# A change to a kernel

A Trainium2 kernel in raw Bass. Each change is traced through the code before it is run; then its result is given, and at the end why.

## The inputs

From the reference program:

~~~python
D_MODEL = 1024
BATCH = 1
SEQ = 256
DEPTH = 2
N_HEADS = 16
N_KV_HEADS = 4
HEAD_DIM = D_MODEL // N_HEADS
GROUP = N_HEADS // N_KV_HEADS
QKV_DIM = (N_HEADS + 2 * N_KV_HEADS) * HEAD_DIM
ROT_DIM = HEAD_DIM // 4
ROPE_THETA = 500000.0
MOBA_BLOCK = 256
MOBA_TOPK = 3
MOBA_QCHUNK = 16
SWA_WINDOW = 128
D_FF = 3584
N_EXPERTS = 8
TOP_K = 2
PLE_DIM = 256
LN_EPS = 1e-5
N_EVEN = (DEPTH + 1) // 2
N_ODD = DEPTH // 2
DN_HEADS = 4
DN_HEAD_DIM = 128
DN_WIDTH = DN_HEADS * DN_HEAD_DIM
DN_CONV = 4
DN_CHUNK = 64
SWA_HEADS = 8
SWA_HEAD_DIM = 64
SWA_WIDTH = SWA_HEADS * SWA_HEAD_DIM
DILATED_CONFIGS = ((128, 1), (512, 4), (2048, 16))
ATTN_BLOCK = 128
ROPE_DIM = SWA_HEAD_DIM // 4
D_MIX = DN_WIDTH + SWA_WIDTH
IN_SPLITS = (3 * DN_WIDTH, DN_WIDTH, DN_HEADS, DN_HEADS, SWA_WIDTH, SWA_WIDTH, SWA_WIDTH)
IN_WIDTH = sum(IN_SPLITS)
D_FF_2 = 2816
FFN_CONV = 3
NORM_EPS = 1e-6
_drawn_inputs = setup_inputs
def setup_inputs(seed=0):
    out = dict(first_inputs(seed))
    for name, value in second_inputs(seed + 1).items():
        if name != "x":
            out[name + "_2"] = value
    return out
def setup_inputs(seed=0):
    import zlib
    import numpy as np
    out = dict(_drawn_inputs(seed))
    spreads = {}
    factors = {'sinks': 5.671, 'post_ffn_norm_2': 3.32}
    for name, (base, spread) in spreads.items():
        noise = np.random.default_rng([zlib.crc32(name.encode()), seed]).standard_normal(out[name].shape)
        drawn = base * np.exp(spread * noise) if base else spread * noise
        out[name] = __import__('jax').numpy.asarray(drawn.astype(out[name].dtype))
    for name, factor in factors.items():
        out[name] = (out[name] * factor).astype(out[name].dtype)
    return out
~~~

## The kernel

This version passes the check below. Parts that the changes do not touch are left out, as marked.

~~~python
from contextlib import ExitStack
import numpy as np
import concourse.bass as bass
from concourse import mybir
F32R = mybir.dt.float32r
F32 = mybir.dt.float32
I32 = mybir.dt.int32
ALU = mybir.AluOpType
ACT = mybir.ActivationFunctionType
AXX = mybir.AxisListType.X
P = 128
S = 256
# ... lines 13 to 16 left out
DH = 64
# ... lines 18 to 22 left out
RAW = 6
# ... lines 24 to 40 left out
def masks():
# ... lines 42 to 45 left out
    def both(rule):
# ... lines 47 to 51 left out
    out[0, :, :384] = both(lambda d: np.where(d >= 0, 0.0, NEG))
    out[1, :, :384] = both(lambda d: np.where((d >= 0) & (d < 128), 0.0, NEG))
    out[2, :, :384] = both(dilated)
# ... lines 55 to 82 left out
    at, cols, n = {}, [], 0
    for name, a in parts.items():
        a = np.asarray(a, dtype=np.float32)
        at[name] = (n, a.shape[1])
# ... lines 87 to 92 left out
class Events:
    def __init__(self, nc, ctx, plan, tag):
        self.nc, self.ctx, self.plan, self.tag = nc, ctx, plan, tag
# ... lines 96 to 111 left out
class Event:
    counts = False
    def __init__(self, events, name, step):
        self.ev, self.name, self.step, self.n = events, events.tag + name, step, 0
        self.sem = events.ctx.enter_context(events.nc.semaphore(self.name)) if step else None
# ... lines 117 to 119 left out
    def mark(self, *key):
        self.n += self.step or 1
        if self.ev.marked is not None:
            self.ev.marked[self] = self.ev.marked.get(self, 0) + (self.step or 1)
            self.ev.plan.in_loop.add((self.name, key))
        self.ev.plan.value[self.name, key] = self.n
        return self.sem, self.step
    def at(self, *key):
        value = self.ev.plan.value
        v = value[self.name, key] if self.ev.plan.counted else value.get((self.name, key), 1)
        if self.counts:
            self.ev.seen = max(self.ev.seen, v + (self.ev.turn is None and (self.name, key) in self.ev.plan.in_loop)
                               * (NE - 1) * self.ev.plan.per.get(self.name, 0))
        if self.ev.turn is not None:
            return self.sem, v + self._turns()
        if (self.name, key) in self.ev.plan.in_loop:
            v += (NE - 1) * self.ev.plan.per.get(self.name, 0)
        return self.sem, v
    def last(self):
        return self.sem, self.n + self._turns()
    def first(self):
        return self.sem, self.step
class Groups(Event):
    counts = True
class Free(Event):
# ... lines 145 to 153 left out
    def mark(self, *key):
        use = 1
        for before, n in self.ev.plan.opens.get(self.name, ()):
            if before < self.ev.seen:
                use = max(use, n)
        self.ev.plan.value[self.name, key] = use
        if self.ev.marked is not None:
            self.ev.plan.in_loop.add((self.name, key))
        return self.sem, 1
def build_program(nc, A, plan, debug=None):
    cst_np, cst_at = constants()
    NC = cst_np.shape[1]
    with ExitStack() as ctx:
        def sb(name, shape, dt=F32):
            return ctx.enter_context(nc.sbuf_tensor(name, shape, dt))
        raw = sb("raw", [P, RAW, UNIT])
        w_hi = sb("w_hi", [P, SPLIT, UNIT], F32R)
        w_lo = sb("w_lo", [P, SPLIT, UNIT], F32R)
        cst = sb("cst", [P, NC])
        X = sb("X", [P, NT, DM])
        R = sb("R", [P, NT, DM])
        x_both = sb("xT", [P, 2, KC, S], F32R)
        xT = [x_both[:, part, :, :] for part in range(2)]
        aT = [sb(f"aT_{part}", [P, KC, S], F32R) for part in ("hi", "lo")]
        hT = [a[:, 0:4, :].rearrange("p (i m) n -> p i m n", m=2) for a in aT]
        hTe = [a[:, 4:8, :].rearrange("p (i m) n -> p i (m n)", m=2) for a in aT]
        xe = [a[:, 0:4, :].rearrange("p c n -> p (c n)").rearrange("p (c n) -> p c n", n=P) for a in xT]
        msk = sb("msk", [P, 1024])
        vec = sb("vec", [P, VSLOTS, DM])
        small = sb("small", [P, 704])
        pos_i = sb("pos_i", [P, NT], I32)
        flag_i = sb("flag_i", [P, 1], I32)
        ARENA = 10240
        arena = sb("arena", [P, ARENA])
        def carve(start, shapes):
            out, at = {}, start
            for name, shape in shapes:
                n = int(np.prod(shape))
                ap = arena[:, at:at + n]
                if len(shape) > 1:
                    letters = "abcd"[:len(shape)]
                    ap = ap.rearrange("p (" + " ".join(letters) + ") -> p " + " ".join(letters),
                                      **{c: s for c, s in zip(letters[1:], shape[1:])})
                out[name] = ap
                at += n
            assert at <= ARENA, at
            return out
        att = carve(0, [("qn", (NT, 1536)), ("kd", (NT, 4, 2, DH)), ("qT", (8, S)), ("kT", (4, S)),
                        ("pt", (2, 384)), ("tmp", (4, 20, 8)), ("pr", (2, 2, ROW))])
        qk2 = vec
        Rf = R[:, :, :].rearrange("p t d -> p (t d)")
        att["s"] = Rf[:, 0:4 * ROW].rearrange("p (i e n) -> p i e n", i=2, e=2)
        att["sg"] = Rf.rearrange("p (a n) -> p a n", n=512)
        dn = carve(0, [("cv", (12, S)), ("z", (NT, 512)), ("gB", (N_DN, P)), ("bB", (N_DN, P)),
                       ("gam", (N_DN, P)), ("kb", (DN_H, S)), ("DT", (N_DN, P)), ("Xl", (N_DN, P))])
        diag = R[:, 0, 0:NT * P].rearrange("p (t n) -> p t n", n=P)
        dn["vb"] = Rf[:, 0:1024].rearrange("p (a n) -> p a n", n=P)
        dn["kbg"] = Rf[:, 1024:1536].rearrange("p (a n) -> p a n", n=P)
        dn["kdec"] = Rf[:, 1536:2048].rearrange("p (a n) -> p a n", n=P)
        dn["LT"] = dn["kb"].rearrange("p a b -> p (a b)").rearrange("p (a n) -> p a n", n=P)
        dn["D"] = dn["gam"]
        dn["AT"] = dn["gB"]
        dn["qk"] = dn["bB"]
        dn["u"] = dn["LT"]
        dn["wT"] = dn["Xl"][:, 0:DN_H, :]
        dn["state"] = dn["Xl"][:, DN_H:, :]
        dn["vn"] = dn["kdec"]
        dn["o"] = dn["D"]
        dn["sqk"] = dn["gam"].rearrange("p a b -> p (a b)").rearrange("p (h n) -> p h n", n=S)
        dn["sqq"] = dn["Xl"].rearrange("p a b -> p (a b)").rearrange("p (h n) -> p h n", n=S)
        dn["baT"] = dn["DT"].rearrange("p a b -> p (a b)")[0:16, 0:S]
        local_qT, local_kT = [arena[:, a:a + 4 * S].rearrange("p (h n) -> p h n", n=S) for a in (1536, 4096)]
        local_tmp = arena[:, 1024:1536].rearrange("p (a b c) -> p a b c", a=4, b=16)
        ffn = carve(0, [("sg", (2, 2, S)), ("cbg", (2, 2, S)), ("cbv", (2, 2, S)), ("gg", (2, 2, S)), ("h", (2, 2, S)),
                        ("sum", (2, 2, S)), ("cor", (2, 2, S))])
        moe = carve(0, [("sel", (NT, P)), ("lgT", (S,)), ("more", (NT, NE, NE)), ("even", (NT, NE, NE)), ("sg", (2, 512)),
                        ("h", (2, 512)), ("ye", (DM,)), ("xt", (DM,)), ("y", (2, NT, DM))])
        xg = nc.dram_tensor("x_by_expert", [(NE + 1) * S, DM], F32, kind="Internal").ap()
        yg = nc.dram_tensor("y_by_expert", [(NE + 1) * S, DM], F32, kind="Internal").ap()
        def blocks_of(a, first):
            return a[first * S:(first + NE) * S, :].rearrange("(e r) d -> e r d", r=S)
        xg_next, yg_before, yg_own = blocks_of(xg, 1), blocks_of(yg, 0), blocks_of(yg, 1)
        turned_in = carve(0, [("w", (4, 4, P))])["w"]
# ... lines 237 to 243 stand in the diff
        ident, ones = C("ident"), C("ones")
        used = [0]
        def sm(*shape):
            n = int(np.prod(shape))
            ap = small[:, used[0]:used[0] + n]
            used[0] += n
            if len(shape) > 1:
                letters = "abcd"[:len(shape)]
                ap = ap.rearrange("p (" + " ".join(letters) + ") -> p " + " ".join(letters),
                                  **{c: s for c, s in zip(letters[1:], shape[1:])})
            return ap
        cos1, sin1 = sm(NT, 8), sm(NT, 8)
        ang, red, rnd = sm(NT, 8), sm(NT, 8), sm(NT, 8)
        pos_f = sm(NT)
        sinks = sm(NHEAD)
        nmax, rsum, rden = sm(2, 2, 2), sm(2, 2, 2), sm(2, 2, 2)
        sums, nmean, ssd, sd, rstd = sm(NT, 2), sm(NT), sm(NT), sm(NT), sm(NT)
        ss = sm(NT, DN_H)
        lg, place8, slot8 = sm(NT, NE), sm(NT, NE), sm(NT, NE)
        hot, hot2 = sm(NT, 2, NE), sm(NT, 2, NE)
        top2, row2, ends = sm(NT, 2), sm(NT, 2), sm(2, NT)
        w1, w2, swap, wlo, whi = sm(NT), sm(NT), sm(NT), sm(NT), sm(NT)
        memb, posx = sm(NT, NE), sm(NT, NE)
        pcol = sm(NT)
        flag_f = sm(1)
        tick = sm(9)
        spare = sm(1)
        ba, beta, sp1, sp2, gl = sm(NT, 8), sm(NT, DN_H), sm(NT, DN_H), sm(NT, DN_H), sm(NT, DN_H)
        eb = sm(NT, 8)
        ssk, rk, brk = sm(NT, DN_H), sm(NT, DN_H), sm(NT, DN_H)
        ssq, rq, rq2 = sm(NT, DN_H), sm(NT, DN_H), sm(NT, DN_H)
        alog, dtb = sm(2, DN_H), sm(2, DN_H)
        ngc, expg, kdsc, bexp = sm(NT, DN_H), sm(NT, DN_H), sm(DN_H), sm(DN_H)
        rn8 = sm(NT, DN_H)
        nsink = sm(NHEAD)
        x_rows = sb("x_rows", [P, 2 * NT], I32)
        y_rows = sb("y_rows", [P, 2 * NT], I32)
        wr = sb("wr", [P, KC, NE])
        wba = sb("wba", [P, 2, KC, 8])
        wr_s = [sb(f"wr_{part}", [P, KC, NE], F32R) for part in ("hi", "lo")]
        wba_s = sb("wba_hi_lo", [P, 2, KC, 16], F32R)
        cw = sb("cw", [P, 2, 12, 4])
        fcw = sb("fcw", [P, 44, 4])
        prew = sb("prew", [P, 2, 2, KC])
        onorm = sb("onorm", [P, P])
        def events(tag):
            ev = Events(nc, ctx, plan, tag)
            class E:
                pass
            E.ev = ev
            E.groups = Groups(ev, "groups", 1)
            E.free = [Free(ev, f"free{b}", 1) for b in range(8)]
            E.dve = ev.new("dve_step")
            E.act = ev.new("act_step")
            E.loaded = [ev.new(f"loaded{s}", 16) for s in range(RAW)]
            E.hi = ev.new("hi_ready")
            E.lo = ev.new("lo_ready")
            E.put = ev.new("ye_stored", 16)
            return E
        M = events("")
        V = events("ovf_")
        for event in V.free + [V.groups]:
            event.n = 1
        ev = M.ev
        x_ready = ev.new("x_ready")
        params = ev.new("params_loaded", 16)
        consts = ev.new("consts_loaded", 16)
        vecs = [ev.new(f"vec_loaded{s}", 16) for s in range(VSLOTS)]
        vec_used = ev.new("vec_used")
        mask_in = ev.new("mask_loaded", 16)
        first_x = [ev.new(f"x_turned_loaded{n}", 16) for n in range(len(PIECES))]
        first_w = [ev.new(f"first_units_loaded{n}", 16) for n in range(len(PIECES) + 1)]
        first_hi, first_lo, zeros_ready = ev.new("first_units_high"), ev.new("first_units_low"), ev.new("zeros_ready")
        xs_ready = ev.new("xT_split")
        wsmall = ev.new("small_weights_split")
        stored = ev.new("stored", 16)
        probs, roped, exped = ev.new("probs"), ev.new("roped"), ev.new("exped")
        stats, rooted, prenorm, hidden = ev.new("stats"), ev.new("rooted"), ev.new("prenorm"), ev.new("hidden")
        meaned, x_half = ev.new("meaned"), ev.new("x_half_ready")
        member, decided, flag_done = ev.new("member"), ev.new("decided"), ev.new("flag_done")
# ... lines 324 to 331 left out
        def turn_before(event, *key):
            sem, v = event.at(*key)
            return sem, v - plan.per.get(event.name, 0)
# ... lines 335 to 373 left out
        TURN = len(EXPERT)
# ... lines 375 to 385 left out
        after = expert_base + NE * TURN
# ... lines 387 to 394 left out
        def wait_loaded(E, eng, i):
# ... lines 396 to 398 left out
            eng.wait_ge(E.loaded[slot].sem, n)
# ... lines 400 to 413 left out
        def split_hi(E, ac, i):
            src = wait_loaded(E, ac, i)
            back = i - SPLIT - (1 if any(i - SPLIT <= w < i for w in whole) else 0)
            if E is V and i < SPLIT:
                ac.wait_ge(E.groups.sem, 1 + E.ev.turn * plan.per.get("ovf_groups", 0))
            elif back >= 0:
                ac.wait_ge(*reader(E, back))
            nc.scalar.copy(w_hi[:, place(i), :], src).then_inc(*E.hi.mark("unit", i))
# ... lines 422 to 441 left out
        block = ctx.enter_context(nc.Block())
        @block.sync
        def _(sp):
            def overflow_loads():
                sp.wait_ge(*flag_done.at())
                r = sp.value_load(flag_i[0:1, 0:1], min_val=0, max_val=1)
                with sp.If(r > 0):
# ... lines 449 to 452 left out
                    with sp.Fori(0, NE) as e:
                        with V.ev.loop(e):
                            sp.wait_ge(V.groups.sem, e * plan.per.get("ovf_groups", 0) + 1)
# ... lines 456 to 477 left out
            for key, arr, idx in stream_order():
                if key == ("experts",):
                    with sp.Fori(0, NE) as e:
                        with ev.loop(e):
                            for j, (ekey, earr, eidx) in enumerate(EXPERT):
# ... lines 483 to 491 left out
                                sem, v = M.lo.at("unit", expert_base + (j - RAW) % TURN)
                                sp.wait_ge(sem, v - plan.per.get("lo_ready", 0) if j < RAW else v)
# ... lines 494 to 621 left out
        def _(pe):
            def open_bank(E, b):
                before, n = E.free[b].opened(E.groups)
                if before:
                    pe.wait_ge(E.free[b].sem, n)
                return bank[b]
# ... lines 628 to 646 left out
            def keep_warm(n, b, tile=None):
                if M.free[b].n:
                    pe.wait_ge(M.free[b].sem, M.free[b].n)
# ... lines 650 to 654 left out
            def idle_products(b, *widths):
                pe.wait_ge(M.free[b].sem, M.free[b].n)
# ... lines 657 to 673 left out
                if t:
                    released(M, unit_at[key], *last)
            def first_parts():
                for n, (i, a, b) in enumerate(PIECES):
                    key = ("qkv", 0, 4 + i)
                    pe.wait_ge(*xs_ready.at("first", n))
                    pe.wait_ge(*(M.lo.at("unit", i) if n in LAST_PIECE else first_lo.at(n)))
                    for t in range(NT):
                        o = open_bank(M, 4 + t) if n == 0 else bank[4 + t]
                        for kc in range(a, b):
                            cols = slice((kc % 4) * 512, (kc % 4 + 1) * 512)
                            mm = mm3(o[:, :], [x[:, kc, t * P:(t + 1) * P] for x in xT], [w_hi[:, i, cols], w_lo[:, i, cols]],
                                     kc == 0, kc == KC - 1)
                        last = ("qkv", 0, 2, t) if i else ("unit",) + key
                        if n in LAST_PIECE and (i or t):
                            mm.then_inc(*M.groups.mark(*last))
                    if n in LAST_PIECE:
                        released(M, unit_at[key], *last)
            def third_part(t):
                key = ("qkv", 0, 0)
                o = open_bank(M, t)
                if t == 0:
                    pe.wait_ge(*first_lo.at(len(PIECES)))
                for kc in range(4):
                    if kc == 2:
                        unit(M, pe, key)
                    cols = slice(kc * 512, (kc + 1) * 512)
                    mm = mm3(o[:, :], [x[:, kc, t * P:(t + 1) * P] for x in xT], [w_hi[:, 2, cols], w_lo[:, 2, cols]], kc == 0, False)
                if t:
                    mm.then_inc(*M.groups.mark("unit", *key))
                    released(M, unit_at[key], "unit", *key)
            def features(L, s, stage=None):
                for i in range(2):
                    key = ("gu", L, s, i)
                    if stage:
                        for t in range(NT):
                            tile_ready(stage, t, (i,))
                    u = unit(M, pe, key)
                    for half in range(2):
                        for m in range(2):
                            b = 4 + 2 * half + m
                            o = open_bank(M, b) if i == 0 else bank[b]
                            both = o[:, :].rearrange("p (a n) -> p a n", a=2)
                            for kc in range(4 * i, 4 * i + 4):
                                c0 = (kc % 4) * 512 + half * 256 + m * P
                                nc.tensor.matmul(both, u[0][:, c0:c0 + P], x_both[:, :, kc, :], start=(kc == 0), stop=False,
                                                 skip_group_check=True)
                                mm = nc.tensor.matmul(o[:, S:2 * S], u[1][:, c0:c0 + P], xT[0][:, kc, :], start=False,
                                                      stop=(kc == KC - 1), skip_group_check=True)
                        if i == 1:
                            mm.then_inc(*M.groups.mark("gu", L, s, half))
                    name = ("gu", L, s, 1) if i else ("unit", "gu", L, s, 0)
                    if i == 0:
                        mm.then_inc(*M.groups.mark(*name))
                    released(M, unit_at[key], *name)
            def features_in(o, key_a, key_b, cols, name_a, names_b, units=range(2)):
                for i, key in ((i, (key_a, key_b)[i]) for i in units):
                    u = unit(M, pe, key)
                    for half in range(2):
                        for m in range(2):
                            for kc in range(4 * i, 4 * i + 4):
                                c0 = (kc % 4) * 512 + cols(half, m)
                                mm = mm3(o[half][:, m * S:(m + 1) * S], [w[:, c0:c0 + P] for w in u],
                                         [a[:, kc, :] for a in xT], kc == 0 and m == 0, kc == KC - 1, lone=False)
                        if i == 1:
                            mm.then_inc(*M.groups.mark(*names_b[half]))
                    if i == 0:
                        mm.then_inc(*M.groups.mark(*name_a))
                        released(M, unit_at[key], *name_a)
                    else:
                        released(M, unit_at[key], *names_b[1])
            def scores(L, p, kc, qT=att["qT"], kT=att["kT"]):
                b = 4 * (1 - p % 2)
                o = [open_bank(M, b + e) for e in range(2)]
                for t in range(NT):
                    for e in range(2):
                        q = qT[DH * e:DH * (e + 1), p, t * P:(t + 1) * P]
                        k = kT[DH * e:DH * (e + 1), kc, 0:(t + 1) * P]
                        mm = nc.tensor.matmul(o[e][:, t * P:(2 * t + 1) * P], q, k, start=True, stop=True)
                        if t == 1:
                            mm.then_inc(*M.groups.mark("sc", L, 2 * p + e))
            def turn_probs(L, p):
                pe.wait_ge(*probs.at(L, p))
                for e in range(2):
                    o = open_bank(M, 6 + e)
# ... lines 759 to 770 stand in the diff
                                          start=False, stop=True)
                mm.then_inc(*M.groups.mark("pv", L, p))
            def turn_heads(L, key, srcs, ready, banks):
                for t in range(NT):
                    pe.wait_ge(*ready(t))
                    o = open_bank(M, banks + t)
                    for c in range(4):
                        mm = nc.tensor.transpose(o[:, c * P:(c + 1) * P], srcs(t, c), ident)
                    mm.then_inc(*M.groups.mark("qkT", L, t, key))
            def turned_heads(L, key, banks):
                for t in range(NT):
                    pe.wait_ge(*M.free[banks + t].at("qkT", L, t, key))
            def out_ready(L, pairs):
                for p in pairs:
                    pe.wait_ge(*M.free[2 + p % 2].at("pv", L, p))
            def mixer(L):
                def keys(t, c):
                    return att["kd"][:, t, c, :, :].rearrange("p a b -> p (a b)")
                def queries(g):
                    return lambda t, c: att["qn"][:, t, (4 * g + c) * P:(4 * g + c + 1) * P]
                stage = (L, "in")
                if L == 0:
                    first_parts()
                else:
                    tile_ready(stage, 0, (0,))
                    part("qkv", L, "qkv", 2, xT, 4, 0, 0)
                    turn_tile(stage, 1, lambda t: x_ready.at(L - 1, "ple", t))
                    tile_ready(stage, 0, (1,))
                    part("qkv", L, "qkv", 2, xT, 4, 1, 0)
                    for i in range(2):
                        tile_ready(stage, 1, (i,))
                        part("qkv", L, "qkv", 2, xT, 4, i, 1)
                for i in range(2):
                    for t in range(NT):
                        if L == 0 and i == 0:
                            third_part(t)
                        else:
                            part("qkv", L, "qkv", 0, xT, 0, i, t)
                if L == 0:
                    pe.wait_ge(*consts.at())
                turn_heads(L, "k", keys, lambda t: roped.at(L, t, NHEAD), 6)
                part("qkv", L, "qkv", 1, xT, 2, 0, 0)
                part("qkv", L, "qkv", 1, xT, 2, 0, 1)
                turn_heads(L, 0, queries(0), lambda t: roped.at(L, t, 0), 6)
                part("qkv", L, "qkv", 1, xT, 2, 1, 0)
                turned_heads(L, "k", 6)
                turned_heads(L, 0, 6)
                scores(L, 0, 0)
                scores(L, 1, 0)
                part("qkv", L, "qkv", 1, xT, 2, 1, 1)
                for i in range(2, 11):
                    if i == 4:
                        turned_heads(L, 1, 2)
                    if i < 8:
                        scores(L, i, i // 2)
                    if i < 10:
                        turn_probs(L, i - 2)
                    if i == 2:
                        turn_heads(L, 1, queries(1), lambda t: roped.at(L, t, 8), 2)
                    if i >= 3:
                        values(L, i - 3)
                    if i >= 8 and i < 10:
                        if i == 8:
                            out_ready(L, range(4))
                        part("wo", L, "wo", 0, aT, 0, 0, i - 8)
                out_projection(L, range(4, 8))
            def out_projection(L, late):
                part("wo", L, "wo", 1, aT, 2, 0, 0)
                if L < 2:
                    part("wo", L, "wo", 1, aT, 2, 0, 1)
                out_ready(L, late)
                part("wo", L, "wo", 0, aT, 0, 1, 0)
                part("wo", L, "wo", 1, aT, 2, 1, 0)
                if L >= 2:
                    part("wo", L, "wo", 1, aT, 2, 0, 1)
                part("wo", L, "wo", 0, aT, 0, 1, 1)
                part("wo", L, "wo", 1, aT, 2, 1, 1)
            def local_attention(L):
                def both(t, c):
                    return qk2[:, t, c * P:(c + 1) * P]
                part("in", L, "in", 6, xT, 2, 0, 1)
                turn_heads(L, 0, both, lambda t: roped.at(L, t, 0), 4)
                turn_heads(L, "k", lambda t, c: both(t, 4 + c), lambda t: roped.at(L, t, 8), 6)
# ... lines 854 to 925 left out
                nc.tensor.matmul(o[:, 0:NE], C("before"), memb[:, 0, :], start=True, stop=True)
                nc.tensor.matmul(o[:, NE:2 * NE], ones, memb[:, 0, :], start=True, stop=False)
                nc.tensor.matmul(o[:, NE:2 * NE], C("before"), memb[:, 1, :], start=False, stop=True)
# ... lines 929 to 1194 left out
                    pe.wait_ge(*zeros_ready.at())
                    keep_warm(WARM_START, 6, arena[:, 0:512])
                mixer(L)
                turn_tile((L, "mix"), 0, lambda t: x_ready.at(L, "mix", t))
                keep_warm(WARM_LN, 6)
                turn_tile((L, "mix"), 1, lambda t: x_ready.at(L, "mix", t), half=lambda t: x_half.at(L, "mix", t))
                idle_products(3, 256)
                if L == 0:
                    dense_ffn(0)
                else:
                    router()
                    gather(M, "moe", "first")
                    idle_products(7, 512, 512)
                    pe.wait_ge(*flag_done.at())
                    r = pe.value_load(flag_i[0:1, 0:1], min_val=0, max_val=1)
                    gathered(M, "moe", "first")
                    with pe.Fori(0, NE) as e:
                        with ev.loop(e):
                            experts(M, "moe", expert_base)
                    with pe.If(r > 0):
                        with pe.Fori(0, NE) as e:
                            with V.ev.loop(e):
                                experts(V, "ovf", 0)
                        for h in range(2):
                            pe.wait_ge(*V.free[h].at("ovf", "ye", h))
                        pe.wait_ge(*V.lo.at("again", SPLIT - 1))
                        for i in range(after, after + RAW):
                            pe.wait_ge(*V.loaded[i % RAW].at("again"))
                embedding_gate(L)
            for L in range(2, 4):
                def enter(which, t):
                    turn_tile((L, which), t, lambda t: prenorm.at(L, which, t), True)
                def gate_part(i, t):
                    tile_ready((L, "in"), t, (i,))
                    part("in", L, "in", 3, xT, 4, i, t)
                enter("in", 0)
                idle_products(7, 512, 512)
                gate_part(0, 0)
                if L == 3:
                    idle_products(7, 512, 256)
                enter("in", 1)
                gate_part(1, 0)
                gate_part(0, 1)
                gate_part(1, 1)
                delta(L)
                local_attention(L)
                enter("mix", 0)
                keep_warm(WARM_RMS, turn_bank((L, "mix"), 1, 0))
                enter("mix", 1)
                idle_products(3, 512, 256)
                dense_ffn(L)
        @block.scalar
        def _(ac):
            def wait_self(E=M):
                ac.wait_ge(*E.act.last())
            def walk(*key):
                ahead(M, split_hi, ac, key)
            def copy_T(stage, L, t):
                for g in range(2):
                    b = turn_bank(stage, t, g)
                    if L < 2:
                        ac.wait_ge(*M.groups.at("tx", stage, t, g))
                        src = bank[b][:, :].rearrange("p (c n) -> p c n", n=P)
                    else:
                        ac.wait_ge(*M.free[b].at("xT", stage, t, g))
                        src = turned_in[:, 2 * t + g, :, :]
                    nc.scalar.copy(xT[0][:, 4 * g:4 * g + 4, t * P:(t + 1) * P], src) \
                        .then_inc(*M.act.mark("xT", stage, t, g))
            def block_out(name, L, n, b0, dst, scale=1.0, tiles=range(NT)):
                for t in tiles:
                    ac.wait_ge(*M.groups.at(name, L, n, t))
                    nc.scalar.activation(dst[:, t, :], bank[b0 + t][:, :], ACT.Copy, scale=scale) \
                        .then_inc(*M.free[b0 + t].mark(name, L, n, t))
            def copy_heads(L, key, banks, dst):
                for t in range(NT):
                    ac.wait_ge(*M.groups.at("qkT", L, t, key))
                    nc.scalar.copy(dst[:, :, t * P:(t + 1) * P], bank[banks + t][:, :].rearrange("p (c n) -> p c n", n=P)) \
                        .then_inc(*M.free[banks + t].mark("qkT", L, t, key))
            def exps(L, p):
                i = p % 2
# ... lines 1275 to 1281 stand in the diff
                        ins = nc.scalar.activation(att["pr"][:, i, e, cols], att["s"][:, i, e, cols], ACT.Exp,
# ... lines 1283 to 1293 stand in the diff
            def mixer(L):
                def block(n, b0, tiles=range(NT)):
                    block_out("qkv", L, n, b0, att["qn"][:, :, n * 512:(n + 1) * 512], DH ** -0.5 if n < 2 else 1.0, tiles)
                if L:
                    walk("qkv", L, 4)
                block(2, 4)
                walk("qkv", L, 5)
                walk("qkv", L, 0)
                block(0, 0)
                copy_heads(L, "k", 6, att["kT"])
                walk("qkv", L, 1)
                copy_heads(L, 0, 6, att["qT"][:, 0:4, :])
                walk("qkv", L, 2)
                nc.scalar.activation(spare, C("rms_eps"), ACT.Exp)
                block(1, 2, (0,))
                exps(L, 0)
                block(1, 2, (1,))
                exps(L, 1)
                for i in range(2, 12):
                    if i >= 4:
                        heads_out(L, i - 4, 0)
                    if i < 10:
                        turned(L, i - 2)
                    if i == 2:
                        copy_heads(L, 1, 2, att["qT"][:, 4:8, :])
                    if i == 8:
                        walk("qkv", L, 3)
                    if i < 8:
                        exps(L, i)
            def local_attention(L):
                copy_heads(L, 0, 4, local_qT)
                copy_heads(L, "k", 6, local_kT)
                for t in range(NT):
                    ac.wait_ge(*M.groups.at("oT", L, t))
                    nc.scalar.copy(aT[0][:, 0:4, t * P:(t + 1) * P], bank[t][:, :].rearrange("p (c n) -> p c n", n=P)) \
                        .then_inc(*M.act.mark("oT", L, t))
                walk("in", L, 12)
                block_out("in", L, 6, 2, att["qn"][:, :, 1024:1536], tiles=(0,))
                exps(L, 0)
                exps(L, 1)
                block_out("in", L, 6, 2, att["qn"][:, :, 1024:1536], tiles=(1,))
                for i in range(2, 8):
                    if i >= 4:
                        heads_out(L, i - 4, 4)
                    if 2 <= i < 6:
                        turned(L, i - 2)
                    if i < 4:
                        exps(L, i)
                    if i == 4:
                        walk("in", L, 13)
            def want_root():
                nc.scalar.activation(spare, C("rms_eps"), ACT.Sqrt)
            def root(L, which, t, src, scale, eps):
                ac.wait_ge(*stats.at(L, which, t))
                nc.scalar.activation(sd[:, t:t + 1], src, ACT.Sqrt, bias=eps, scale=scale).then_inc(*rooted.mark(L, which, t))
            def norm_root(L, which, t):
                ac.wait_ge(*meaned.at(L, which, t))
                space = moe_junk if (L, which) == (1, "ffn") else junk
                nc.scalar.activation(space[:, t, :], R[:, t, :], ACT.Square, bias=nmean[:, t:t + 1], accum_out=ssd[:, t:t + 1]) \
                    .then_inc(*M.act.mark("var", L, which, t))
                ac.wait_ge(*M.act.at("var", L, which, t))
                nc.scalar.activation(sd[:, t:t + 1], ssd[:, t:t + 1], ACT.Sqrt, bias=C("ln_eps"), scale=1.0 / DM) \
                    .then_inc(*rooted.mark(L, which, t))
            def squares_of(L, which, t, ready):
                wait_self()
                ac.wait_ge(*ready)
                nc.scalar.activation(junk[:, t, :], X[:, t, :], ACT.Square, accum_out=ss[:, t, 0:1]).then_inc(*M.act.mark("ss", L, which, t))
            def sum_squares(L, which, t, ready):
                squares_of(L, which, t, ready)
                root_of(L, which, t)
            def root_of(L, which, t):
                ac.wait_ge(*M.act.at("ss", L, which, t))
                nc.scalar.activation(sd[:, t:t + 1], ss[:, t, 0:1], ACT.Sqrt, bias=C("rms_eps"), scale=1.0 / DM) \
                    .then_inc(*rooted.mark(L, which, t))
            def half_squares(L, which, t, halves):
                wait_self()
                for name, th, nb, b, key in halves:
                    if th == t:
                        ac.wait_ge(*M.groups.at(name, L, *key))
                        nc.scalar.activation(junk[:, t, nb * 512:(nb + 1) * 512], bank[b][:, :], ACT.Square,
                                             accum_out=ss[:, t, nb:nb + 1]).then_inc(*M.act.mark("sq", L, which, nb, t))
                root(L, which, t, ss[:, t, 0:1], 1.0 / DM, C("rms_eps"))
            def corrections(L, s, half):
# ... lines 1377 to 1380 left out
                for m in range(2):
                    ins = nc.scalar.copy(ffn["cor"][:, half, m, :], bank[4 + 2 * half + m][:, S:2 * S])
# ... lines 1383 to 1432 left out
            def gathered(E, tag, which):
                for g in range(2):
                    ac.wait_ge(*E.groups.at(tag, which, "ga", g))
                    nc.scalar.copy(xe[0][:, 4 * g:4 * g + 4, :], bank[2 + g][:, :].rearrange("p (c n) -> p c n", n=P)) \
                        .then_inc(*E.act.mark(tag, which, "xe", g))
            def experts(E, tag, base):
# ... lines 1439 to 1457 left out
                def turned(f):
# ... lines 1459 to 1461 left out
                    nc.scalar.copy(hTe[0][:, f % 2, :], bank[2 + f % 2][:, :]).then_inc(*E.act.mark(tag, "hTe", f))
# ... lines 1463 to 1477 left out
                for h in range(2):
                    nc.scalar.copy(moe["ye"][:, h * 512:(h + 1) * 512], bank[h][:, :]).then_inc(*E.free[h].mark(tag, "ye", h))
                walk("dn", EXP_STEPS - 1, 1)
            def delta(L):
# ... lines 1482 to 1501 left out
                nc.scalar.copy(dn["baT"], bank[6][0:16, 0:S]).then_inc(*M.free[6].mark("ba", L))
# ... lines 1503 to 1548 left out
                for n in range(1, LEVELS):
                    if n == LEVELS - 1:
                        block_out("in", L, 5, 6, qk2[:, :, 512:1024])
                    for t in range(NT):
                        mine = slice(t * DN_H, (t + 1) * DN_H)
                        ac.wait_ge(*M.groups.at("lv", L, n, "X", t))
                        nc.scalar.copy(dn["Xl"][:, mine, :], bank[t][:, :].rearrange("p (h n) -> p h n", n=P)) \
                            .then_inc(*M.free[t].mark("lv", L, n, "X", t))
                        if n > 1:
                            ac.wait_ge(*M.groups.at("lv", L, n - 1, "DT", t))
                            nc.scalar.copy(dn["DT"][:, mine, :], bank[4 + t][:, :].rearrange("p (h n) -> p h n", n=P)) \
# ... lines 1560 to 1564 left out
                nc.scalar.copy(dn["u"][:, 0:DN_H, :].rearrange("p a b -> p (a b)"), bank[0][:, :]).then_inc(*M.free[0].mark("u", L, 0))
                ac.wait_ge(*M.groups.at("u", L, 1))
                nc.scalar.copy(dn["u"][:, DN_H:, :].rearrange("p a b -> p (a b)"), bank[1][:, :]).then_inc(*M.free[1].mark("u", L, 1))
                ac.wait_ge(*M.groups.at("wT", L))
                nc.scalar.copy(dn["wT"].rearrange("p a b -> p (a b)"), bank[4][:, :]).then_inc(*M.free[4].mark("wT", L))
                ac.wait_ge(*M.groups.at("state", L))
                nc.scalar.copy(dn["state"].rearrange("p a b -> p (a b)"), bank[5][:, :]).then_inc(*M.free[5].mark("state", L))
# ... lines 1572 to 1583 left out
            for n, (i, a, b) in enumerate(PIECES):
                cols = slice(a % 4 * 512, (b - 1) % 4 * 512 + 512)
                ac.wait_ge(*first_x[n].at())
                nc.scalar.copy(xT[0][:, a:b, :], Rf.rearrange("p (c n) -> p c n", n=S)[:, a:b, :]).then_inc(*M.act.mark("xT", "first", n))
# ... lines 1588 to 1591 left out
                nc.scalar.copy(w_hi[:, i, cols], raw[:, i, cols]) \
# ... lines 1593 to 1595 left out
            nc.scalar.copy(w_hi[:, 2, 0:half], raw[:, 2, 0:half]).then_inc(*first_hi.mark(len(PIECES)))
            wait_loaded(M, ac, 2)
            nc.scalar.copy(w_hi[:, 2, half:UNIT], raw[:, 2, half:UNIT]).then_inc(*M.hi.mark("unit", 2))
# ... lines 1599 to 1605 left out
            for L in range(2):
# ... lines 1607 to 1611 left out
                if L == 1:
                    ac.wait_ge(*params.at("wr"))
                    nc.scalar.copy(wr_s[0][:, :, :], wr[:, :, :]).then_inc(*M.act.mark("wr"))
# ... lines 1615 to 1631 left out
                else:
# ... lines 1633 to 1635 left out
                    nc.scalar.copy(moe["lgT"][0:NE, :], bank[0][0:NE, 0:S]).then_inc(*M.free[0].mark("router"))
# ... lines 1637 to 1650 left out
                    with ac.If(r > 0):
# ... lines 1652 to 1657 left out
                        for i in range(SPLIT):
                            nc.scalar.copy(w_hi[:, place(after + i), :], raw[:, (after + i) % RAW, :]) \
# ... lines 1660 to 1665 left out
                def sigmoid(nb, t):
                    ac.wait_ge(*M.groups.at("pg", L, nb, t))
                    nc.scalar.activation(att["sg"][:, 2 * nb + t, :], bank[2 * nb + t][:, :], ACT.Sigmoid) \
# ... lines 1669 to 1682 left out
            for L in range(2, 4):
                if L == 2:
# ... lines 1685 to 1689 left out
                    nc.scalar.copy(wba_s[:, :, :, 0:8], wba[:, :, :, :]).then_inc(*M.act.mark("wba"))
# ... lines 1691 to 1719 left out
        def _(ve):
# ... lines 1721 to 1744 left out
            def vec_row(v):
                s = v % VSLOTS
                ve.wait_ge(vecs[s].sem, 16 * (v // VSLOTS + 1))
                return vec[:, s, :]
            def rope(L, blocks, h0, h1, cos, sin, tiles=range(NT)):
                n_h = h1 - h0
                for t in tiles:
                    for name, n, b in blocks:
                        ve.wait_ge(*M.free[b + t].at(name, L, n, t))
                    q = (att["qn"] if L < 2 else qk2)[:, t, h0 * DH:h1 * DH].rearrange("p (h d) -> p h d", d=DH)
# ... lines 1755 to 1757 left out
                    tm = [(att["tmp"] if L < 2 else local_tmp)[:, i, 0:n_h, :] for i in range(4)]
# ... lines 1759 to 1764 left out
                    if h0 == NHEAD:
                        chain(last)
                        k = att["qn"][:, t, 1024:1280].rearrange("p (h d) -> p h d", d=DH)
                        V_.tensor_copy(att["kd"][:, t, :, 0, :], k)
                        last = V_.tensor_copy(att["kd"][:, t, :, 1, :], k)
                    last.then_inc(*roped.mark(L, t, h0))
                    ve.wait_ge(*roped.at(L, t, h0))
            def scores(L, p):
                i, b = p % 2, 4 * (1 - p % 2)
                if p == 0:
                    ve.wait_ge(mask_in.sem, 16 * (L + 1 if L < 2 else 2 * L))
                if p >= 2:
                    ve.wait_ge(*exped.at(L, p - 2))
                if L == 1:
                    V_.tensor_copy(att["s"][:, i, :, P:ROW:ROW - P - 1], nsink[:, 2 * p:2 * p + 2].unsqueeze(2).to_broadcast([P, 2, 2]))
                for e in range(2):
                    ve.wait_ge(*M.groups.at("sc", L, 2 * p + e))
                    for q, (a, c, at) in enumerate(TILES):
                        h = 2 * p + e
                        ins = V_.tensor_tensor_reduce(att["s"][:, i, e, at:at + c - a], bank[b + e][:, a:c], msk[:, a:c], -1.0,
# ... lines 1785 to 1787 left out
            def normalise(L, p):
# ... lines 1789 to 1791 left out
                for q, (a, c, at) in enumerate(TILES):
                    pr = att["pr"][:, i, :, at:at + c - a]
                    ins = V_.tensor_tensor(pr, pr, rden[:, i, :, q:q + 1].to_broadcast([P, 2, c - a]), ALU.mult)
                ins.then_inc(*probs.mark(L, p))
            def heads_rest(L, p, out0):
                ve.wait_ge(*M.groups.at("pv", L, p))
                ve.wait_ge(*M.act.at("aT", L, p))
                V_.tensor_tensor(aT[1][:, out0 + p, :], bank[2 + p % 2][:, 0:S], aT[0][:, out0 + p, :].bitcast(F32), ALU.subtract) \
                    .then_inc(*M.free[2 + p % 2].mark("pv", L, p))
# ... lines 1801 to 2067 left out
            def delta(L):
# ... lines 2069 to 2114 left out
                ve.wait_ge(mask_in.sem, 16 * (2 * L - 1))
# ... lines 2116 to 2291 left out
            for L in range(2):
# ... lines 2293 to 2328 left out
                else:
# ... lines 2330 to 2343 left out
                    with ve.If(r > 0):
                        for n, event in enumerate(V.free + [V.groups]):
                            V_.memset(tick[:, n:n + 1], 0.0).then_inc(event.sem, 1)
# ... lines 2347 to 2366 left out
                def gated_by(nb, t):
                    ve.wait_ge(*M.free[2 * nb + t].at("pg", L, nb, t))
                    ve.wait_ge(*M.groups.at("pp", L, nb, t))
                    V_.tensor_tensor(att["sg"][:, 2 * nb + t, :], att["sg"][:, 2 * nb + t, :], bank[4 + 2 * nb + t][:, :], ALU.mult) \
# ... lines 2371 to 2373 left out
                    ins = V_.tensor_tensor(x, x, att["sg"][:, 2 * nb + t, :], ALU.add)
# ... lines 2375 to 2434 left out
def layout(a):
# ... lines 2436 to 2443 left out
    def paired(g, u):
        lead, n = g.shape[:-2], g.shape[-1] // 256
        k = len(lead)
        both = np.stack([w.reshape(lead + (2, 4, P, n, 256)) for w in (g, u)], axis=-2)
        both = both.transpose(tuple(range(k)) + (k + 3, k, k + 2, k + 1, k + 4, k + 5))
        return np.ascontiguousarray(both).reshape(lead + (n, 2, P, UNIT))
# ... lines 2450 to 2469 left out
    for L in range(2):
        rowsv += [np32("ln_mix_g")[L], np32("ln_mix_b")[L], np32("ln_ffn_g")[L], np32("ln_ffn_b")[L]]
    for L in range(2):
# ... lines 2473 to 2517 left out
~~~

## The check

Each version is built for the chip and then run in the instruction-level simulator with its race detector on. The run must end, and the outputs must be finite and agree with the reference within bounds. A version can fail by a data race, a semaphore race, a deadlock, NaN or inf, wrong values, a read of memory that it has not written, or a refusal by the build. The simulator fills memory that was never written with NaN and refuses most reads of bytes that still belong to an earlier tile.

## Change 1, to the kernel above

~~~diff
--- before.py
+++ after.py
@@ -237,7 +237,9 @@
         junk = arena[:, 7680:9728].rearrange("p (t d) -> p t d", t=NT)
         moe_junk = arena[:, 768:2816].rearrange("p (t d) -> p t d", t=NT)
         pT = arena[:, 9728:10240].rearrange("p (c n) -> p c n", c=2)
-        bank = [ctx.enter_context(nc.psum_tensor(f"bank{b}", [P, 512], F32)) for b in range(8)]
+        bank = [ctx.enter_context(nc.psum_tensor(f"bank{b}", [P, 512], F32)) for b in range(6)]
+        last_banks = ctx.enter_context(nc.psum_tensor("banks6_7", [P, 1024], F32))
+        bank += [last_banks[:, 0:512], last_banks[:, 512:1024]]
         def C(name, a=0, b=None):
             at, n = cst_at[name]
             return cst[:, at + a:at + (n if b is None else b)]
@@ -759,12 +761,13 @@
                     for c in range(3):
                         at = c * P + (c > 0)
                         mm = nc.tensor.transpose(o[:, c * P:(c + 1) * P], att["pr"][:, p % 2, e, at:at + P], ident)
-                    mm.then_inc(*M.groups.mark("pt", L, 2 * p + e))
+                mm.then_inc(*M.groups.mark("pt", L, p))
             def values(L, p):
                 o = open_bank(M, 2 + p % 2)
                 vcol = [1280 + DH * (p // 2)] * 2 if L < 2 else [1024 + DH * (2 * p + e) for e in range(2)]
                 for e in range(2):
-                    pe.wait_ge(*M.free[6 + e].at("pt", L, 2 * p + e))
+                    if e == 0:
+                        pe.wait_ge(*M.free[6].at("pt", L, p))
                     nc.tensor.matmul(o[DH * e:DH * (e + 1), 0:S], att["qn"][:, 0, vcol[e]:vcol[e] + DH], att["pt"][:, e, 0:S],
                                      start=True, stop=False)
                     mm = nc.tensor.matmul(o[DH * e:DH * (e + 1), P:S], att["qn"][:, 1, vcol[e]:vcol[e] + DH], att["pt"][:, e, S:S + P],
@@ -1275,7 +1278,7 @@
                 for e in range(2):
                     ac.wait_ge(*M.free[4 * (1 - i) + e].at("sc", L, 2 * p + e))
                 if p >= 2:
-                    ac.wait_ge(*M.groups.at("pt", L, 2 * (p - 2) + 1))
+                    ac.wait_ge(*M.groups.at("pt", L, p - 2))
                 for e in range(2):
                     for q, (a, b, at) in enumerate(TILES):
                         cols = slice(at, at + b - a + (L == 1))
@@ -1283,11 +1286,11 @@
                                                    bias=nmax[:, i, e, q:q + 1], scale=-1.0, accum_out=rsum[:, i, e, q:q + 1])
                 ins.then_inc(*exped.mark(L, p))
             def turned(L, p):
-                for e in range(2):
-                    ac.wait_ge(*M.groups.at("pt", L, 2 * p + e))
-                    if p and e == 0:
-                        ac.wait_ge(*M.groups.at("pv", L, p - 1))
-                    nc.scalar.copy(att["pt"][:, e, :], bank[6 + e][:, 0:384]).then_inc(*M.free[6 + e].mark("pt", L, 2 * p + e))
+                ac.wait_ge(*M.groups.at("pt", L, p))
+                if p:
+                    ac.wait_ge(*M.groups.at("pv", L, p - 1))
+                both = last_banks[:, :].rearrange("p (e n) -> p e n", e=2)
+                nc.scalar.copy(att["pt"][:, :, :], both[:, :, 0:384]).then_inc(*M.free[6].mark("pt", L, p))
             def heads_out(L, p, out0):
                 ac.wait_ge(*M.groups.at("pv", L, p))
                 nc.scalar.copy(aT[0][:, out0 + p, :], bank[2 + p % 2][:, 0:S]).then_inc(*M.act.mark("aT", L, p))
~~~

### Trace

1. The hunks, in order.
- Hunk 1: PSUM banks 6 and 7 become one tensor `last_banks` [128, 1024] fp32. `bank[6]` and `bank[7]` are its column halves.
- Hunk 2a, TensorE `turn_probs`: the `M.groups` mark moves out of the `e` loop, key `("pt", L, p)`, one per pair.
- Hunk 2b, TensorE `values`: one wait, on `M.free[6]` key `("pt", L, p)`, in place of waits on `free[6]` and `free[7]`.
- Hunk 3a, ScalarE `exps`: the wait key becomes `("pt", L, p - 2)`.
- Hunk 3b, ScalarE `turned`: one copy of `both[:, :, 0:384]` into `att["pt"][:, :, :]`, marking `M.free[6]` only. No mark on `M.free[7]` remains here.

2. Space and legality. Six tensors of 2 KiB plus one of 4096 bytes per partition make 16384 bytes, the same eight banks. Each `bank[6 + e]` is 512 fp32 columns, so every matmul output stays within 2 KiB. The tensor is allocated after six whole banks, so its halves start at bytes 12288 and 14336. The new copy reads [128, 2, 384] fp32 with a step of 512 elements inside the tensor's own 1024-element row, and `att["pt"]` is carved as (2, 384), so the shapes agree. The Trainium skill, "Advanced Engine Details and Errata", states that trn2 can read several PSUM banks with a single instruction. ScalarE reading PSUM and writing SBUF is legal.

3. Are the bytes read by the copy written first? `turn_probs` writes `o[:, c * P:(c + 1) * P]` for c = 0, 1, 2, columns 0 to 383, in bank 6 for e = 0 and bank 7 for e = 1. The copy reads exactly these columns. The mark sits on the last transpose, c = 2 of e = 1. The Trainium skill, "TensorE: Matmul & The Clock Gate", states that matmuls start and end in program order, so an increment on the last one covers the earlier ones. `ac.wait_ge(*M.groups.at("pt", L, p))` therefore orders the copy after all six transposes.

4. `exps` overwrites `att["pr"][:, i]`, which `turn_probs(L, p - 2)` reads. The old key `2 * (p - 2) + 1` named the last transpose of pair p - 2, and the new key `p - 2` names the same instruction. For p = 2 this is pair 0, for p = 7 pair 5. The wait is unchanged in meaning.

5. `values(L, p)` reads `att["pt"][:, e, :]` for both e. One copy now writes both halves and increments `free[6]` on completion. The wait at e = 0 stands ahead of all four matmuls in TensorE's stream. The next overwrite of `att["pt"]`, in `turned(L, p + 1)`, still waits on `("pv", L, p)`. Both directions are ordered.

6. The wait that goes with the removed mark. `turn_probs` still runs `o = open_bank(M, 6 + e)` for e = 0 and 1. `open_bank` does `before, n = E.free[b].opened(E.groups)` and, if `before`, `pe.wait_ge(E.free[b].sem, n)`. It waits on bank b's own semaphore. Before the change `turned` incremented `free[7]` once per pair, after reading bank 7. Now each pair opens bank 7 and nothing in the pair increments `free[7]`. Two questions follow: is the overwrite of bank 7 still ordered, and can the wait on `free[7]` be met?

7. The overwrite. `turn_probs(L, p + 1)` opens bank 6 first, at e = 0, and waits for `free[6]`, which the combined copy of pair p increments after reading both banks. The e = 1 transposes stand later in the same stream. In `mixer` the order is i = 2: `turn_probs(0)`; i = 3: `turn_probs(1)`, `values(0)`; up to i = 9: `turn_probs(7)`, `values(6)`; i = 10: `values(7)`. After `values(7)` has waited on `free[6]` for pair 7, any later write to bank 7 is behind the last copy. The write-after-read on bank 7 is closed through `free[6]`.

8. What n counts. The body of `opened`, lines 145 to 153, is left out. The printed `Free.mark` shows the scheme: it loops `for before, n in self.ev.plan.opens.get(self.name, ())`, takes `use = max(use, n)` over opens with `before < self.ev.seen`, stores `use` as the value to wait for, and returns `self.sem, 1`. It never advances `self.n`. The value stored for a mark is thus a number taken from the list of opens, while the semaphore itself rises by 1 per mark. These agree only when each open of a bank is paired with one increment. `keep_warm` and `idle_products` also wait on `M.free[b].n`, a counter that the printed `mark` leaves alone. The loop `for event in V.free + [V.groups]: event.n = 1`, matched by one `memset(...).then_inc(event.sem, 1)` each, fits a counter of uses that must equal the increments.

9. Bank 7 in layer 0, by hand. `turn_heads(L, "k", ..., 6)` opens bank 6 + 1 at t = 1, use 1, and `copy_heads(L, "k", 6, ...)` marks `free[7]`, value 1. `turn_heads(L, 0, ..., 6)` opens it again, use 2, needing 1, and `copy_heads(L, 0, 6, ...)` raises it to 2. `turn_probs(0, 0)` at e = 1 is use 3 and needs 2, which is met. `turned(0, 0)` raises `free[6]` only. `turn_probs(0, 1)` at e = 1 is use 4 and needs the release of use 3, value 3. The semaphore stands at 2.

10. Can anything else raise `free[7]` to 3? In the printed ScalarE `mixer`, `block(2, 4)` marks banks 4 and 5, `block(0, 0)` banks 0 and 1, `block(1, 2)` and `copy_heads(L, 1, 2, ...)` banks 2 and 3. The printed VectorE code marks banks 2 and 3 in `heads_rest`, and the score banks are 4, 5, 0, 1. Later marks on bank 7, such as `block_out("in", L, 5, 6, ...)`, follow TensorE groups issued after the blocked wait. TensorE stops at i = 3 of layer 0. ScalarE stops at `turned(0, 1)` on `("pt", 0, 1)`, and VectorE stops on the next scores or `pv` group it lacks.

11. A second place with the same mismatch, independent of the value `opened` returns. A later mark on `free[7]` stores `use`, the open's number, which now includes eight unmatched opens per layer. In `local_attention`, `copy_heads(L, "k", 6, local_kT)` makes such a mark. In `mixer(1)`, `turned_heads(L, "k", 6)` runs `pe.wait_ge(*M.free[banks + t].at("qkT", L, t, key))` at t = 1. That value would exceed the increments by eight if the list numbers the opens, as `Free.mark` indicates.

12. Count of `M.groups`. It now takes one mark per pair, not two. Every wait reads its value through `at`, and `seen` after the wait on `("pt", L, p)` exceeds the group count at the opening of bank 6 for pair p, so `free[6]` gets the right use number.

13. Weighing. Data order holds on all changed accesses, the riskiest being the rewrite of bank 7, closed by the `free[6]` wait in `open_bank(M, 6)`. The builder's handling of the two-bank read is not printed and no fault is shown there. The unmatched opens of bank 7 leave a wait that no increment can meet, on every schedule, as far as `Free.mark` shows the counting. The forecast is a deadlock, with TensorE blocked on `free7` at the second `turn_probs` of layer 0.

Verdict before the run: it deadlocks (chance of passing: 14 in 100).

### Result

The version deadlocked.

~~~text
DeadlockException: Deadlock detected!
simulate(): machine quiescent with 22 timeline(s) still parked — deadlock:
  core 0 I-10237: parked on SemWait { wait: SyncWait { sync_type: semaphore, id: 100, ant_name: Some("groups"), wait_mode: sem_ge_imm, wait_value: Some(25), wait_reg: None }, receive_overhead_ns: 4 }
  core 0 I-12971: parked on SemWait { wait: SyncWait { sync_type: semaphore, id: 100, ant_name: Some("groups"), wait_mode: sem_ge_imm, wait_value: Some(27), wait_reg: None }, receive_overhead_ns: 7 }
  core 0 I-1308: parked on SemWait { wait: SyncWait { sync_type: semaphore, id: 108, ant_name: Some("free7"), wait_mode: sem_ge_imm, wait_value: Some(3), wait_reg: None }, receive_overhead_ns: 29 }
[cut]
~~~

## Trying a fix

Step 9 found this fault: I-1308 waits for `free7` at 3 while two increments exist. The two `groups` waits, 25 and 27, are likely the stalled consumers of step 10. The pair must open only bank 6, whose release covers both halves; step 11's inflated uses then disappear too.

~~~diff
--- before.py
+++ after.py
@@ -758,5 +758,5 @@
                 pe.wait_ge(*probs.at(L, p))
                 for e in range(2):
-                    o = open_bank(M, 6 + e)
+                    o = bank[7] if e else open_bank(M, 6)
                     for c in range(3):
                         at = c * P + (c > 0)
~~~

Bank 7 no longer gains an open without a release, so its later counts match again. Rewrites follow the `free[6]` wait, and pair 0 follows `turned_heads(L, 0, 6)`. In `local_attention` the order rests on a likely left-out wait for `local_kT`, whose copy releases `free[7]`. The left-out `opened` and the handling of a two-bank tensor remain risks, but neither shows a fault, so a pass is likely. Chance of passing: 85 in 100.

The patched version passed the check.

The run confirms that bank 7 needs no open of its own in `turn_probs`; it was not run on a chip. The patch cures the fault, adds no wait and keeps the merged copy. Bank 7 gives up its separate guard in `turn_probs`: its order now rests on `free[6]`, for pair 0 of `mixer` on `turned_heads(L, 0, 6)`, and, in `local_attention`, on a left-out wait that the try called likely. The pass with the race detector on fits that guess but does not print the line.

## Why change 1 failed

The rule is one increment per counted open of a bank. It is inferred from `Free.mark` and `open_bank`, since the body of `opened` is not printed. In the original kernel `turned` marked `M.free[6 + e]` once per bank, which paired every open in `turn_probs` with an increment.

A chip would hang too (not run): the Trainium skill, "Debugging Trainium Hangs", lists unsatisfiable semaphore waits as a cause of hangs.

The trace in hindsight. Step 9 decided the case, and its count held.

One count in step 11 is too wide: "eight unmatched opens per layer" holds for layers 0 and 1, while ScalarE's `local_attention` runs `turned` for four pairs (`2 <= i < 6`) in layers 2 and 3.

Steps 8, 9 and 11 rested on the left-out body of `opened`, inferred from `Free.mark`; the wait value in the deadlock message bears out that inference for the opens before the stall. Step 10 covered printed code when it found no other mark on `free[7]` in time, and the deadlock agrees. Its stopping points for ScalarE and VectorE are likely the two `groups` waits.

Step 11's second mismatch was never reached, and the patched version lacks it, since `turn_probs` no longer opens bank 7. That version keeps the two-bank copy, so the build and the simulator accept it.

To carry over. When two per-bank release increments are merged into one, list every wait and use counter on the semaphore that lost its increment, including those inside helpers such as `open_bank`, and count opens against increments through the second loop trip.
